# A change to a kernel

A Trainium2 kernel in Tile for eight cores. Each change is traced through the code before it is run; then its result is given, and at the end why.

## The inputs

From the reference program:

~~~python
D_MODEL = 1024
BATCH = 1
SEQ = 1024
DEPTH = 2
N_A = DEPTH // 2
N_B = DEPTH - N_A
CHUNK = 64
LEFT_CHUNKS = 8
BAND = (LEFT_CHUNKS + 1) * CHUNK
PAD = LEFT_CHUNKS * CHUNK
D_RNN = D_MODEL
LRU_BLOCKS = 8
LRU_BW = D_RNN // LRU_BLOCKS
CONV_W = 4
LRU_C = 8.0
N_HEADS = 16
HEAD_DIM = D_MODEL // N_HEADS
MAX_REL = 2 * CHUNK
MIN_REL = -(CHUNK - 1)
NREL = MAX_REL - MIN_REL + 1
D_FF = 4 * D_MODEL
EPS = 1e-6
kernel_name = 'yoco_rglru_chunk_relbias_hybrid'
_drawn_inputs = setup_float32
def setup_float32(seed: int = 0) -> dict:
    key = jax.random.key(0)
    ks = jax.random.split(key, 24)
    f32 = jnp.float32
    def nrm(k, shape, fan_in):
        return jax.random.normal(k, shape, f32) * (fan_in ** -0.5)
    def gain(k, shape):
        return 1.0 + 0.05 * jax.random.normal(k, shape, f32)
    x = jax.random.normal(ks[0], (BATCH, SEQ, D_MODEL), f32)
    a_norm = gain(ks[1], (N_A, D_MODEL))
    a_w_in = nrm(ks[2], (N_A, D_MODEL, 2 * D_RNN), D_MODEL)
    a_conv_w = nrm(ks[3], (N_A, CONV_W, D_RNN), CONV_W)
    a_conv_b = 0.01 * jax.random.normal(ks[4], (N_A, D_RNN), f32)
    a_w_gate = nrm(ks[5], (N_A, LRU_BLOCKS, LRU_BW, 2 * LRU_BW), LRU_BW)
    a_b_gate = 0.01 * jax.random.normal(ks[6], (N_A, LRU_BLOCKS, 2 * LRU_BW), f32)
    u = jax.random.uniform(ks[7], (N_A, D_RNN), f32, 0.9, 0.999)
    base = u ** (1.0 / LRU_C)
    a_lambda = jnp.log(base) - jnp.log1p(-base)
    a_w_out = nrm(ks[8], (N_A, D_RNN, D_MODEL), D_RNN)
    kv_norm = gain(ks[9], (D_MODEL,))
    w_kv = nrm(ks[10], (D_MODEL, 2 * N_HEADS * HEAD_DIM), D_MODEL)
    k_norm = gain(ks[11], (HEAD_DIM,))
    b_norm = gain(ks[12], (N_B, D_MODEL))
    b_w_q = nrm(ks[13], (N_B, D_MODEL, N_HEADS * HEAD_DIM), D_MODEL)
    b_q_norm = gain(ks[14], (N_B, HEAD_DIM))
    b_rel_bias = 0.1 * jax.random.normal(ks[15], (N_B, N_HEADS, NREL), f32)
    b_w_o = nrm(ks[16], (N_B, N_HEADS * HEAD_DIM, D_MODEL), N_HEADS * HEAD_DIM)
    mlp_norm = gain(ks[17], (DEPTH, D_MODEL))
    w_up = nrm(ks[18], (DEPTH, D_MODEL, D_FF), D_MODEL)
    w_down = nrm(ks[19], (DEPTH, D_FF, D_MODEL), D_FF)
    return {'x': x, 'a_norm': a_norm, 'a_w_in': a_w_in, 'a_conv_w': a_conv_w,
            'a_conv_b': a_conv_b, 'a_w_gate': a_w_gate, 'a_b_gate': a_b_gate,
            'a_lambda': a_lambda, 'a_w_out': a_w_out, 'kv_norm': kv_norm, 'w_kv': w_kv,
            'k_norm': k_norm, 'b_norm': b_norm, 'b_w_q': b_w_q, 'b_q_norm': b_q_norm,
            'b_rel_bias': b_rel_bias, 'b_w_o': b_w_o, 'mlp_norm': mlp_norm,
            'w_up': w_up, 'w_down': w_down}
def setup_float32(seed=0):
    import zlib
    import numpy as np
    out = dict(_drawn_inputs(seed))
    spreads = {}
    factors = {'a_b_gate': 8.0,
     'kv_norm': 5.237,
     'k_norm': 8.0,
     'b_norm': 8.0,
     'b_q_norm': 8.0,
     'b_rel_bias': 8.0}
    for name, (base, spread) in spreads.items():
        noise = np.random.default_rng([zlib.crc32(name.encode()), seed]).standard_normal(out[name].shape)
        drawn = base * np.exp(spread * noise) if base else spread * noise
        out[name] = __import__('jax').numpy.asarray(drawn.astype(out[name].dtype))
    for name, factor in factors.items():
        out[name] = (out[name] * factor).astype(out[name].dtype)
    return out
def setup_inputs():
    return {k: jnp.asarray(v).astype(jnp.bfloat16) for k, v in setup_float32(0).items()}
~~~

## The kernel

This version passes the check below.

~~~python
import numpy as np
import concourse.bass as bass
import concourse.tile as tile
from concourse import mybir
from concourse.kernels.custom_comms.operand import get_peer_info
from concourse.libnrt import ArmIdentity
F32 = mybir.dt.float32
F16 = mybir.dt.float16
BF16 = mybir.dt.bfloat16
ACTF = mybir.ActivationFunctionType
ALU = mybir.AluOpType
AX = mybir.AxisListType
ET = mybir.EngineType
ALL = ("core_a", "core_b", "hbm")
EPS = 1e-6
D = 1024
NK = 8
PIECES = [(256 * i, 256 * i + 256) for i in range(4)]
M_GROUPS = [(0, 1), (2, 3), (4, 5), (6,), (7,)]
HS = 64.0
GROUPS = [list(range(8))]
SET_LNEXP = "natural_log_exp_and_others"
SET_TANH = "exp_and_others"
SET_SQRT = "sqrt_and_others"
SET_GELU = "gelu_apprx_tanh_and_others"
PHYS = {ArmIdentity(k, n=128).logical: ArmIdentity(k, n=128).pa for k in range(128)}
def peer_mask(src, dst):
    return get_peer_info(src, dst).peer_dma_mask
def input_shard_spec():
    return {
        "a_conv_w": (None, None, ALL),
        "a_conv_b": (None, ALL),
        "a_w_gate": (None, ALL, None, None),
        "a_b_gate": (None, ALL, None),
        "a_lambda": (None, ALL),
        "b_rel_bias": (None, ALL, None),
        "w_up": (None, None, "hbm"),
        "w_down": (None, "hbm", None),
    }
def kernel(tc: tile.TileContext, ins: dict, outs: list) -> None:
    nc = tc.nc
    out = outs[0]
    V, S, G, T, Y = nc.vector, nc.scalar, nc.gpsimd, nc.tensor, nc.sync
    eye_d = nc.inline_tensor(np.eye(128, dtype=np.float16), name="eye_const")
    bias_scratch = nc.dram_tensor("bias_scratch", [2, 256], F16)
    with (
        tc.sbuf_pool(name="cst", bufs=1) as cst,
        tc.sbuf_pool(name="wp", bufs=11) as wp,
        tc.sbuf_pool(name="act", bufs=1) as act,
        tc.sbuf_pool(name="wk", bufs=3) as wk,
        tc.psum_pool(name="ps", bufs=1) as ps,
        tc.manual_schedule(engines={ET.Activation, ET.DVE, ET.PE}),
    ):
        turn_of = [0]
        def mm1(name="mm1", dt=F32, n=512, tag=None):
            if tag is None:
                tag = ("mm1", "acc")[turn_of[0] % 2]
                turn_of[0] += 1
            return ps.tile([128, n], dt, name=name, tag=tag, bufs=2)
        pb = []
        def wide_pool(first=False):
            if not first:
                pb.pop().__exit__(None, None, None)
            cm = tc.psum_pool(name="pb%d" % turn_of[0], bufs=2, reuse_waits="tile")
            pb[:] = [cm]
            wide[0] = cm.__enter__()
        wide = [None]
        def mm2(name="mm2"):
            return wide[0].tile([128, 1024], F32, name=name, tag="mm2")
        def narrow_pool():
            pb.pop().__exit__(None, None, None)
            cm = tc.psum_pool(name="pn", bufs=4, reuse_waits="tile")
            pb.append(cm)
            wide[0] = cm.__enter__()
        wide_pool(True)
        ghT = act.tile([128, 2, 8, 64], F16, name="ghT")
        xAB0 = act.tile([128, 2, 2, NK, 64], F16, name="xAB0")
        xAB1 = act.tile([128, 2, 2, NK, 64], F16, name="xAB1")
        h1 = act.tile([128, NK, 128], F16, name="h1")
        hid = act.tile([128, 2, 16, 128], F16, name="hid")
        prt0 = act.tile([128, 2, 512], F16, name="prt0")
        prt1 = act.tile([128, 2, 512], F16, name="prt1")
        k_all = act.tile([128, 8, 128], F16, name="k_all")
        q_all = act.tile([128, 8, 128], F16, name="q_all")
        v_all = act.tile([128, 8, 128], F16, name="v_all")
        o_all = act.tile([128, 2, 8, 64], F16, name="o_all")
        outg = [act.tile([128, 8, c1 - c0], BF16, name="outg%d" % i) for i, (c0, c1) in enumerate(PIECES)]
        shared = [ghT, xAB0, xAB1, prt0, prt1, k_all, q_all, v_all, o_all] + outg
        xT = wp.tile([128, NK, 512], BF16, name="xT0", tag="w"), wp.tile([128, NK, 512], BF16, name="xT1", tag="w")
        xTo = act.tile([128, NK, 128], BF16, name="xTo")
        pa_cm = tc.sbuf_pool(name="pa", bufs=1)
        pa = pa_cm.__enter__()
        win = pa.tile([128, 2, NK, 128], BF16, name="win")
        w_in = ins["a_w_in"][0].rearrange("(k p) (h n) -> p h k n", p=128, h=2)
        prowA = cst.tile([8, 128], BF16, name="prowA")
        prowC = cst.tile([8, 128], BF16, name="prowC")
        prow2 = cst.tile([34, 128], BF16, name="prow2")
        eye = cst.tile([128, 128], F16, name="eye")
        wg = pa.tile([128, 256], BF16, name="wg")
        rb = cst.tile([2, 192], BF16, name="rb")
        def rows_of(name):
            ap = ins[name]
            if name == "a_conv_w":
                return ap[0]
            if name == "a_b_gate":
                return ap[0, 0].rearrange("(g p) -> g p", p=128)
            if len(ap.shape) == 1:
                return ap.rearrange("(k p) -> k p", p=128)
            return ap.rearrange("l (k p) -> (l k) p", p=128)
        for t in range(4):
            Y.dma_start_transpose(out=xT[t // 2][:, :, 256 * (t % 2):256 * (t % 2) + 256],
                                  in_=ins["x"][0, 256 * t:256 * t + 256, :])
        G.dma_start(out=eye[:], in_=eye_d[:, :])
        G.dma_start(out=prowA[:], in_=rows_of("a_norm"))
        spid = S.partition_id()
        S.dma_start(out=win[:, 1, :, :], in_=w_in[:, 1, :, bass.ds(spid * 128, 128)])
        row = 0
        for name in ("a_conv_w", "a_conv_b", "a_b_gate", "a_lambda"):
            v = rows_of(name)
            G.dma_start(out=prowC[row:row + v.shape[0], :], in_=v)
            row += v.shape[0]
        G.dma_start(out=wg[:], in_=ins["a_w_gate"][0, 0])
        pid = Y.partition_id()
        Y.dma_start(out=win[:, 0, :, :], in_=w_in[:, 0, :, bass.ds(pid * 128, 128)])
        for h in range(2):
            Y.dma_start_transpose(out=xTo[:, :, 64 * h:64 * h + 64], in_=ins["x"][0, bass.ds(pid * 64 + 512 * h, 64), :])
        with tc.collective(
            replica_groups=GROUPS, sems=20, shared_outs=[t[:] for t in shared]
        ) as cc:
            sems = iter(cc.sems)
            def to_rank0(dst, src):
                sem = next(sems)
                for arm in tc.SwitchCoreId([ET.Pool], n=128):
                    rank = arm.logical % 8
                    root = PHYS[arm.logical - rank]
                    if rank:
                        mask = peer_mask(arm.pa, root)
                        cc.remote_dma(dst[:, rank, :], src, remote_sem=sem, pid=root.pnc, routing_id=root.rid,
                                      dma_engine_mask=mask)
                    else:
                        inc = 0
                        for r in range(1, 8):
                            inc += bin(peer_mask(PHYS[arm.logical + r], root)).count("1")
                        cc.wait_inc(sem, inc, acquire=[dst[:, 1:8, :]])
            def all2all(dst, src):
                sem = next(sems)
                inc = cc.remote_dma_broadcast_einops(dst, src, remote_sem=sem, rearrange="R p S f -> S p R f")
                cc.wait_inc(sem, inc, acquire=[dst])
            def to_peer(dst, src):
                sem = next(sems)
                for arm in tc.SwitchCoreId([ET.Pool], n=128):
                    cc.remote_dma(dst, src, remote_sem=sem, pid=arm.pa.pnc ^ 1, routing_id=arm.pa.rid,
                                  dma_engine_mask=0xFFFF)
                cc.wait_inc(sem, 16, acquire=[dst])
            stream = []
            def after(inst, earlier):
                tc.add_manual_dep(inst.ins, earlier.ins.name,
                                  mybir.DependencyInfo(mybir.DependencyClass.Sync, mybir.DependencyReason.DATA),
                                  reason="weights are loaded between the exchanges")
            def piece(t, ap, gate=None):
                i = Y.dma_start(out=t, in_=ap)
                if gate is not None:
                    after(i, gate)
                if len(stream) >= 2:
                    after(i, stream[-2])
                stream.append(i)
            def chunk(name, ap, gate=None):
                t = wp.tile(list(ap.shape), BF16, name=name, tag="w")
                piece(t[:], ap, gate)
                return t
            def chunks(name, aps, gate=None):
                return [chunk("%s%d" % (name, i), a, gate if i == 0 else None) for i, a in enumerate(aps)]
            def rows4(w):
                r = w.rearrange("(c j p) n -> c p j n", p=128, j=4)
                return [r[i] for i in range(r.shape[0])]
            def colsw(w, n=512):
                r = w.rearrange("(k p) n -> p k n", p=128)
                return [r[:, :, n * i:n * i + n] for i in range(w.shape[1] // n)]
            w_out = chunks("wo_a", rows4(ins["a_w_out"][0]))
            up0 = chunks("up0_", colsw(ins["w_up"][0])[0:1])
            row = 0
            for name in ("mlp_norm", "kv_norm", "b_norm"):
                v = rows_of(name)
                G.dma_start(out=prow2[row:row + v.shape[0], :], in_=v)
                row += v.shape[0]
            for v in (ins["k_norm"].rearrange("(o p) -> o p", o=1), ins["b_q_norm"][:, :]):
                for h in range(2):
                    G.dma_start(out=prow2[row:row + 1, 64 * h:64 * h + 64], in_=v)
                row += 1
            G.dma_start(out=rb[:], in_=ins["b_rel_bias"][0])
            epsc = cst.tile([128, 4], F32, name="epsc")
            V.memset(epsc[:, 0:1], EPS)
            V.memset(epsc[:, 1:2], EPS / HS)
            ones = cst.tile([128, 128], F16, name="ones")
            V.memset(ones[:], 1.0)
            onesD = cst.tile([128, 128], BF16, name="onesD")
            V.memset(onesD[:], 1.0 / D)
            bones = cst.tile([128, 128], BF16, name="bones")
            V.memset(bones[:], 0.0)
            V.memset(bones[0:64, 0:64], 1.0)
            V.memset(bones[64:128, 64:128], 1.0)
            rx = cst.tile([2, 256], F16, name="rx")
            V.memset(rx[:], 0.0)
            recp = pa.tile([128, 3 + D], F16, name="recp")
            V.memset(recp[:, 0:3], 0.0)
            winS = pa.tile([128, 2, NK, 128], F16, name="winS")
            cdg = pa.tile([128, 4, 128], BF16, name="cdg")
            gm = pa.tile([128, D], F16, name="gm")
            rsb = pa.tile([128, D], F32, name="rsb")
            cv = pa.tile([128, D], F16, name="cv")
            tr = pa.tile([128, D], F32, name="tr")
            ti = pa.tile([128, D], F32, name="ti")
            aa = pa.tile([128, D], F32, name="aa")
            th = tr
            hh = pa.tile([128, D], F32, name="hh")
            a2 = hh
            gl = pa.tile([128, D], F16, name="gl")
            gh = pa.tile([128, D], F16, name="gh")
            halves = [slice(0, 512), slice(512, 1024)]
            S.preload_act_table_set(SET_LNEXP)
            eyeD = cst.tile([128, 128], F32, name="eyeD")
            V.tensor_scalar(out=eyeD[:], in0=eye[:], scalar1=1.0 / D, scalar2=None, op0=ALU.mult)
            an_b = cst.tile([128, NK], BF16, name="an_b")
            def win_scale(eng, h, k0, k1):
                eng.tensor_tensor(out=winS[:, h, k0:k1], in0=win[:, h, k0:k1],
                                  in1=an_b[:, k0:k1].unsqueeze(2).to_broadcast([128, k1 - k0, 128]), op=ALU.mult)
            def gram(h, p=None, cs_=range(4)):
                p = mm1("gram") if p is None else p
                for c in cs_:
                    cs = slice(128 * c, 128 * c + 128)
                    for k in range(NK):
                        T.matmul(p[:, cs], lhsT=xT[h][:, k, cs], rhs=xT[h][:, k, cs],
                                 start=(k == 0), stop=(k == NK - 1), skip_group_check=True)
                return p
            def gram_diag(h, p):
                V.tensor_tensor(out=gm[:, halves[h]].rearrange("p (c t) -> p c t", c=4),
                                in0=p[:].rearrange("p (c t) -> p c t", c=4),
                                in1=eyeD[:].unsqueeze(1).to_broadcast([128, 4, 128]), op=ALU.mult)
            def row_rstd(h):
                sl = halves[h]
                p = mm1("msq")
                T.matmul(p[:], lhsT=ones[:], rhs=gm[:, sl], start=True, stop=True)
                S.activation(out=rsb[:, sl], in_=p[:], func=ACTF.Ln, bias=epsc[:, 0:1])
                S.activation(out=rsb[:, sl], in_=rsb[:, sl], func=ACTF.Exp, scale=-0.5)
            def proj_in(p, h, part, ks):
                for k in ks:
                    T.matmul(p[:], lhsT=winS[:, part, k, :], rhs=xT[h][:, k, :], start=(k == 0), stop=(k == NK - 1))
            def rec_evac(h, p, a=0, w=512):
                V.tensor_tensor(out=recp[:, 3 + 512 * h + a:3 + 512 * h + a + w], in0=p[:, a:a + w],
                                in1=rsb[:, 512 * h + a:512 * h + a + w], op=ALU.mult)
            def conv(h, a=0, w=512):
                p = mm1("cv%d" % h)
                s0 = 512 * h + a
                for k in range(4):
                    T.matmul(p[:, 0:w], lhsT=cdg[:, k, :], rhs=recp[:, s0 + k:s0 + k + w],
                             start=(k == 0), stop=(k == 3))
                V.tensor_scalar(out=cv[:, s0:s0 + w], in0=p[:, 0:w], scalar1=cb, scalar2=None, op0=ALU.add)
            def gates(h):
                p = mm2("gt%d" % h)
                for g in range(2):
                    T.matmul(p[:, 512 * g:512 * g + 512], lhsT=wg[:, 128 * g:128 * g + 128], rhs=cv[:, halves[h]],
                             start=True, stop=True)
                return p
            def gate_act(h, pg):
                sl = halves[h]
                S.activation(out=tr[:, sl], in_=pg[:, 0:512], func=ACTF.Tanh, scale=0.5, bias=hbg[:, 0:1])
                S.activation(out=aa[:, sl], in_=tr[:, sl], func=ACTF.Exp, scale=nk4[:], bias=nk4[:])
                S.activation(out=th[:, sl], in_=tr[:, sl], func=ACTF.Tanh, scale=k4[:], bias=k4[:])
                S.activation(out=ti[:, sl], in_=pg[:, 512:1024], func=ACTF.Tanh, scale=0.5, bias=hbg[:, 1:2])
            def decay(h):
                sl = halves[h]
                V.tensor_tensor(out=a2[:, sl], in0=aa[:, sl], in1=aa[:, sl], op=ALU.mult)
                V.scalar_tensor_tensor(out=th[:, sl], in0=a2[:, sl], scalar=1.0, in1=th[:, sl], op0=ALU.add, op1=ALU.mult)
            def drive(h):
                sl = halves[h]
                V.scalar_tensor_tensor(out=ti[:, sl], in0=ti[:, sl], scalar=1.0, in1=cv[:, sl], op0=ALU.add, op1=ALU.mult)
            def warm_up(n):
                p = mm1("warm")
                for _ in range(n):
                    T.matmul(p[:], lhsT=ones[:], rhs=ones[:].unsqueeze(1).to_broadcast([128, 4, 128]), start=True, stop=True)
            warm_up(8)
            g0 = gram(0, None, range(2))
            pp = mm1("ppA")
            T.matmul(pp[:, 0:8], lhsT=prowA[:], rhs=eye[0:8, 0:8], start=True, stop=True)
            V.tensor_copy(out=an_b[:], in_=pp[:, 0:8])
            warm_up(5)
            win_scale(V, 1, 0, 8)
            gram(0, g0, range(2, 4))
            gram_diag(0, g0)
            pp = mm1("ppC")
            T.matmul(pp[:, 0:8], lhsT=prowC[:], rhs=eye[0:8, 0:8], start=True, stop=True)
            pc = cst.tile([128, 8], F32, name="pc")
            V.tensor_copy(out=pc[:], in_=pp[:, 0:8])
            cw, cb, bg, lam = pc[:, 0:4], pc[:, 4:5], pc[:, 5:7], pc[:, 7:8]
            lt = cst.tile([128, 8], F32, name="lt")
            S.activation(out=lt[:, 0:1], in_=lam, func=ACTF.Abs)
            S.activation(out=lt[:, 1:2], in_=lt[:, 0:1], func=ACTF.Exp, scale=-1.0)
            V.tensor_scalar(out=lt[:, 2:3], in0=lt[:, 1:2], scalar1=1.0, scalar2=None, op0=ALU.add)
            S.activation(out=lt[:, 3:4], in_=lt[:, 2:3], func=ACTF.Ln)
            V.tensor_scalar(out=lt[:, 3:4], in0=lt[:, 3:4], scalar1=1e-30, scalar2=None, op0=ALU.add)
            V.tensor_scalar(out=lt[:, 2:3], in0=lt[:, 2:3], scalar1=-1.0, scalar2=1e-30, op0=ALU.add, op1=ALU.add)
            V.reciprocal(out=lt[:, 2:3], in_=lt[:, 2:3])
            V.tensor_tensor(out=lt[:, 3:4], in0=lt[:, 3:4], in1=lt[:, 2:3], op=ALU.mult)
            V.tensor_tensor(out=lt[:, 3:4], in0=lt[:, 3:4], in1=lt[:, 1:2], op=ALU.mult)
            V.tensor_scalar(out=lt[:, 4:5], in0=lam, scalar1=-1.0, scalar2=0.0, op0=ALU.mult, op1=ALU.max)
            V.tensor_tensor(out=lt[:, 4:5], in0=lt[:, 4:5], in1=lt[:, 3:4], op=ALU.add)
            k4 = cst.tile([128, 1], F32, name="k4")
            nk4 = cst.tile([128, 1], F32, name="nk4")
            V.tensor_scalar(out=k4[:], in0=lt[:, 4:5], scalar1=4.0, scalar2=None, op0=ALU.mult)
            V.tensor_scalar(out=nk4[:], in0=lt[:, 4:5], scalar1=-4.0, scalar2=None, op0=ALU.mult)
            r0 = mm1("rec0")
            proj_in(r0, 0, 1, range(0, 5))
            row_rstd(0)
            proj_in(r0, 0, 1, range(5, NK))
            for k in range(4):
                V.tensor_scalar(out=cdg[:, k, :], in0=eye[:], scalar1=cw[:, k:k + 1], scalar2=None, op0=ALU.mult)
            hbg = cst.tile([128, 2], F32, name="hbg")
            V.tensor_scalar(out=hbg[:], in0=bg, scalar1=0.5, scalar2=None, op0=ALU.mult)
            g1 = gram(1)
            rec_evac(0, r0)
            gram_diag(1, g1)
            conv(0)
            win_scale(V, 0, 0, 8)
            row_rstd(1)
            S.preload_act_table_set(SET_TANH)
            r1 = mm1("rec1")
            proj_in(r1, 1, 1, range(0, NK))
            pg0 = gates(0)
            gate_act(0, pg0)
            rec_evac(1, r1, 0, 256)
            rec_evac(1, r1, 256, 256)
            gp0 = mm1("gate0")
            proj_in(gp0, 0, 0, range(0, 1))
            conv(1, 0, 256)
            conv(1, 256, 256)
            proj_in(gp0, 0, 0, range(1, 4))
            pg1 = gates(1)
            proj_in(gp0, 0, 0, range(4, NK))
            gp1 = mm1("gate1")
            proj_in(gp1, 1, 0, range(NK))
            def keep_warm(rhs, n):
                p = mm1("warm")
                for _ in range(n):
                    T.matmul(p[:], lhsT=eye[:], rhs=rhs, start=True, stop=True)
            def gate_in(h, p):
                V.tensor_tensor(out=gl[:, halves[h]], in0=p[:], in1=rsb[:, halves[h]], op=ALU.mult)
            def scan(h):
                sl = halves[h]
                V.tensor_tensor(out=ti[:, sl], in0=th[:, sl], in1=ti[:, sl], op=ALU.mult)
                V.tensor_tensor_scan(out=hh[:, sl], data0=aa[:, sl], data1=ti[:, sl],
                                     initial=0.0 if h == 0 else hcar[:], op0=ALU.mult, op1=ALU.add)
            def sqrt(h):
                S.preload_act_table_set(SET_SQRT)
                S.activation(out=th[:, halves[h]], in_=th[:, halves[h]], func=ACTF.Sqrt, scale=0.25)
                S.preload_act_table_set(SET_GELU)
            def gated(h):
                sl = halves[h]
                S.activation(out=gl[:, sl], in_=gl[:, sl], func=ACTF.Gelu_apprx_tanh)
                c0, c1, c2 = 512 * h, 512 * h + 192, 512 * h + 512
                G.tensor_tensor(out=gh[:, c0:c1], in0=hh[:, c0:c1], in1=gl[:, c0:c1], op=ALU.mult)
                return V.tensor_tensor(out=gh[:, c1:c2], in0=hh[:, c1:c2], in1=gl[:, c1:c2], op=ALU.mult)
            sent = [None]
            def out_proj(w, src, res, dst, xAB, gain, h, eng):
                t = slice(64 * h, 64 * h + 64)
                for g in range(2):
                    ms = slice(4 * g, 4 * g + 4)
                    p = mm1("op")
                    for j in range(4):
                        m = 4 * g + j
                        for s in range(8):
                            T.matmul(p[:, 64 * j:64 * j + 64], lhsT=w[s // 4][:, s % 4, 128 * m:128 * m + 128],
                                     rhs=src[:, h, s, :], start=(s == 0), stop=(s == 7), skip_group_check=True)
                    yield
                    V.tensor_tensor(out=dst[:, ms, t], in0=p[:, 0:256].rearrange("p (m t) -> p m t", m=4),
                                    in1=res[:, ms, t], op=ALU.add)
                    sent[0] = eng.tensor_tensor(out=xAB[:, h, 0, ms, :], in0=dst[:, ms, t],
                                    in1=gain[:, ms].unsqueeze(2).to_broadcast([128, 4, 64]), op=ALU.mult)
                    yield
                to_peer(xAB[:, h, 1].rearrange("p k t -> p (k t)"), xAB[:, h, 0].rearrange("p k t -> p (k t)"))
            def k_outer(p, n, ks, lhsT, rhs, w=128, last=True):
                for i, k in enumerate(ks):
                    for j in range(n):
                        T.matmul(p[:, w * j:w * j + w], lhsT=lhsT(j, k), rhs=rhs(k), start=(i == 0 and j == 0),
                                 stop=(last and i == len(ks) - 1), skip_group_check=True)
            def mlp_up(up, xAB, h, j, r=None, dve=True):
                p = mm1("up")
                n = 2 if r is None else 1
                rs = slice(0, 2) if r is None else slice(r, r + 1)
                k_outer(p, 4, range(NK), lambda f, k: up[j][:, k, 128 * f:128 * f + 128],
                        lambda k: xAB[:, h, rs, k, :], w=64 * n)
                o = hid[:, rs, 4 * j:4 * j + 4, 64 * h:64 * h + 64].rearrange("p r f t -> p f r t")
                r_ = wk.tile([128, 512], F16, name="relu", tag="relu")
                i_ = S.activation(out=r_[:, 0:256 * n], in_=p[:, 0:256 * n], func=ACTF.Relu)
                rv = r_[:, 0:256 * n].rearrange("p (f r t) -> p f r t", f=4, r=n)
                (V if dve else G).tensor_tensor(out=o, in0=rv, in1=rv, op=ALU.mult)
                return i_
            def run(*gens):
                for g in gens:
                    for _ in g:
                        pass
            decay(0)
            drive(0)
            gate_in(0, gp0)
            sqrt(0)
            scan(0)
            hcar = pa.tile([128, 1], F32, name="hcar")
            V.tensor_copy(out=hcar[:], in_=hh[:, 511:512])
            g0_ = gated(0)
            S.preload_act_table_set(SET_TANH)
            pp = mm1("pp2")
            T.matmul(pp[:, 0:34], lhsT=prow2[:], rhs=eye[0:34, 0:34], start=True, stop=True)
            pc2 = cst.tile([128, 34], F32, name="pc2")
            V.tensor_copy(out=pc2[:], in_=pp[:, 0:34])
            kvn, bn, gkq = pc2[:, 16:24], pc2[:, 24:32], pc2[:, 32:34]
            mn = cst.tile([128, 16], F32, name="mn")
            V.tensor_scalar(out=mn[:], in0=pc2[:, 0:16], scalar1=HS ** -0.5, scalar2=None, op0=ALU.mult)
            gate_in(1, gp1)
            gate_act(1, pg1)
            keep_warm(cv[:, 0:512], 9)
            all2all(ghT[:, 0], gh[:, halves[0]].rearrange("p (s t) -> p s t", s=8))
            up0.append(chunk("up0_1", colsw(ins["w_up"][0])[1], g0_))
            w_up2 = colsw(ins["w_up"][0])[2]
            t_up2 = wp.tile(list(w_up2.shape), BF16, name="up0_2", tag="w")
            up0.append(t_up2)
            piece(t_up2[:, 0:4, :], w_up2[:, 0:4, :])
            op0 = out_proj(w_out, ghT, xTo, h1, xAB0, mn, 0, G)
            next(op0)
            next(op0)
            next(op0)
            V.tensor_tensor(out=a2[:, halves[1]], in0=aa[:, halves[1]], in1=aa[:, halves[1]], op=ALU.mult)
            next(op0)
            V.scalar_tensor_tensor(out=th[:, halves[1]], in0=a2[:, halves[1]], scalar=1.0, in1=th[:, halves[1]],
                                   op0=ALU.add, op1=ALU.mult)
            drive(1)
            run(op0)
            piece(t_up2[:, 4:8, :], w_up2[:, 4:8, :], sent[0])
            sqrt(1)
            scan(1)
            g1_ = gated(1)
            S.preload_act_table_set(SET_LNEXP)
            all2all(ghT[:, 1], gh[:, halves[1]].rearrange("p (s t) -> p s t", s=8))
            up0.append(chunk("up0_3", colsw(ins["w_up"][0])[3], g1_))
            pa_cm.__exit__(None, None, None)
            late_cm = tc.sbuf_pool(name="late", bufs=1, reuse_waits="tile")
            late = late_cm.__enter__()
            def gain_mul(m, o, i_, g):
                if m % 2 == 0:
                    S.activation(out=o, in_=i_, func=ACTF.Copy, scale=g)
                else:
                    V.tensor_scalar(out=o, in0=i_, scalar1=g, scalar2=None, op0=ALU.mult)
            def squares(hT, name, eng):
                sq = late.tile([128, NK, 128], BF16, name="sq_" + name, tag="sqh")
                for a, b in ((0, 4), (4, 6), (6, 8)):
                    eng.tensor_tensor(out=sq[:, a:b, :], in0=hT[:, a:b, :], in1=hT[:, a:b, :], op=ALU.mult)
                return sq
            def meansq_row(sq):
                p = mm1("ms")
                for k in range(NK):
                    T.matmul(p[:, 0:128], lhsT=onesD[:], rhs=sq[:, k, :], start=(k == 0), stop=(k == NK - 1))
                return p
            def meansq_col(sq):
                p = mm1("msc")
                for k in range(NK):
                    T.matmul(p[:, 0:1], lhsT=sq[:, k, :], rhs=onesD[:, 0:1], start=(k == 0), stop=(k == NK - 1))
                return p
            def mlp_scale(p, n):
                s = late.tile([128, 128], F32, name="msc", tag="msc")
                S.activation(out=s[:, 0:n], in_=p[:, 0:n], func=ACTF.Ln, scale=1.0 / HS, bias=epsc[:, 1:2])
                S.activation(out=s[:, 0:n], in_=s[:, 0:n], func=ACTF.Exp, scale=-1.0)
                return s
            mlp_up(up0, xAB0, 0, 0, 0)
            mlp_up(up0, xAB0, 0, 1, 0)
            mlp_up(up0, xAB0, 0, 0, 1)
            mlp_up(up0, xAB0, 0, 1, 1)
            run(out_proj(w_out, ghT, xTo, h1, xAB0, mn, 1, V))
            gates_at = {"mlp0": sent[0]}
            sqh = squares(h1, "h1", V)
            mlp_up(up0, xAB0, 0, 2)
            rfar = cst.tile([2, 1], F32, name="rfar")
            V.tensor_copy(out=rfar[:], in_=rb[:, 191:192])
            V.tensor_scalar(out=rx[:, 0:192], in0=rb[:], scalar1=rfar[:], scalar2=None, op0=ALU.subtract)
            G.dma_start(out=bias_scratch[:, :], in_=rx[:])
            brev = cst.tile([128, 192], F16, name="brev")
            for h in range(2):
                src = bias_scratch[h:h + 1, :]
                ov = bass.AP(src.tensor, src.offset, [[1, 64], [1, 192]])
                G.dma_start(out=brev[64 * h:64 * h + 64, :], in_=ov)
            mlp_up(up0, xAB0, 1, 0, 0)
            mlp_up(up0, xAB0, 1, 1, 0)
            st = {}
            st["s"] = mlp_scale(meansq_row(sqh), 128)
            mlp_up(up0, xAB0, 1, 0, 1)
            mlp_up(up0, xAB0, 1, 1, 1)
            mlp_up(up0, xAB0, 1, 2)
            mlp_up(up0, xAB0, 0, 3)
            mlp_up(up0, xAB0, 1, 3)
            dn0 = chunks("dn0_", rows4(ins["w_down"][0]), gates_at["mlp0"])
            wkv = chunks("wkv", colsw(ins["w_kv"]))
            wq = chunks("wq", colsw(ins["b_w_q"][0]))
            wo = chunks("wo_b", rows4(ins["b_w_o"][0]))
            qbd = late.tile([128, 16, 128], F16, name="qbd")
            obd = late.tile([128, 16, 128], F16, name="obd")
            Pbuf = late.tile([128, 6, 640], F16, name="Pbuf")
            for t in (qbd, obd, Pbuf):
                V.memset(t[:], 0.0)
            snd = late.tile([128, 2, 512], F16, name="snd", tag="snd", bufs=2)
            def dn_w(m, f):
                return dn0[f // 4][:, f % 4, 128 * m:128 * m + 128]
            for n in range(2):
                pB = mm1("dnB")
                k_outer(pB, 4, range(16), lambda j, f: dn_w(4 * n + j, f), lambda f: hid[:, 1, f, :])
                S.activation(out=snd[:, n, :], in_=pB[:], func=ACTF.Copy)
                to_peer(prt0[:, n, :], snd[:, n, :])
            hp = late.tile([128, NK, 128], F32, name="hp", tag="hp")
            for n in range(2):
                V.tensor_tensor(out=hp[:, 4 * n:4 * n + 4, :], in0=prt0[:, n, :].rearrange("p (m t) -> p m t", m=4),
                                in1=st["s"][:].unsqueeze(1).to_broadcast([128, 4, 128]), op=ALU.mult)
                V.tensor_tensor(out=hp[:, 4 * n:4 * n + 4, :], in0=hp[:, 4 * n:4 * n + 4, :],
                                in1=h1[:, 4 * n:4 * n + 4, :], op=ALU.add)
            h2 = late.tile([128, NK, 128], F16, name="h2")
            hk = late.tile([128, NK, 128], F16, name="hk")
            hq = late.tile([128, NK, 128], F16, name="hq")
            sc = st["s"]
            for ms in M_GROUPS:
                n = len(ms)
                pA = mm1("dnA")
                for j, m in enumerate(ms):
                    o = pA[:, 128 * j:128 * j + 128]
                    for f in range(16):
                        T.matmul(o, lhsT=dn_w(m, f), rhs=hid[:, 0, f, :], start=(f == 0), stop=(f == 15), skip_group_check=True)
                t = wk.tile([128, 2, 128], F32, name="mo", tag="mo")
                V.tensor_tensor(out=t[:, 0:n, :], in0=pA[:, 0:128 * n].rearrange("p (m t) -> p m t", m=n),
                                in1=sc[:].unsqueeze(1).to_broadcast([128, n, 128]), op=ALU.mult)
                V.tensor_tensor(out=h2[:, ms[0]:ms[0] + n, :], in0=t[:, 0:n, :], in1=hp[:, ms[0]:ms[0] + n, :], op=ALU.add)
                for m in ms:
                    gain_mul(m, hk[:, m, :], h2[:, m, :], kvn[:, m:m + 1])
            for m in range(NK):
                gain_mul(m, hq[:, m, :], h2[:, m, :], bn[:, m:m + 1])
            sq2 = squares(h2, "h2", G)
            Q_PARTS = [(0, 4), (4, 6), (6, 8)]
            def proj_T(hx, w, name, parts, mid):
                ps_ = []
                for i, (m0, m1) in enumerate(parts):
                    p = mm1(name)
                    ps_.append(p)
                    for q in range(4):
                        for k in (2 * q, 2 * q + 1):
                            for m in range(m0, m1):
                                T.matmul(p[:, 128 * (m - m0):128 * (m - m0) + 128],
                                         lhsT=w[m // 4][:, k, 128 * (m % 4):128 * (m % 4) + 128], rhs=hx[:, k, :],
                                         start=(k == 0 and m == m0), stop=(k == NK - 1), skip_group_check=True)
                        mid(i, q, ps_)
                return ps_
            def add_eps(sq, n):
                V.tensor_tensor(out=sq[:], in0=sq[:], in1=ebc[:].unsqueeze(1).to_broadcast([128, n, 128]), op=ALU.add)
            def head_sq(p, name, i, n, eps=False):
                sq = late.tile([128, n, 128], BF16, name="sq" + name, tag="sqn%d" % i)
                S.activation(out=sq[:].rearrange("p s t -> p (s t)"), in_=p[:, 0:128 * n], func=ACTF.Square)
                if eps:
                    add_eps(sq, n)
                return sq
            def head_norm(p, sq, dst, gcol, m0, m1, pe_eps=False):
                n = m1 - m0
                pn = mm2("hn")[:, 0:128 * n]
                T.matmul(pn, lhsT=bones[:], rhs=sq[:], start=True, stop=not pe_eps)
                if pe_eps:
                    T.matmul(pn, lhsT=bones[:], rhs=ebc[:].unsqueeze(1).to_broadcast([128, n, 128]), start=False, stop=True)
                r = wk.tile([128, 512], F32, name="hr", tag="hr", bufs=2)
                S.activation(out=r[:, 0:128 * n], in_=pn, func=ACTF.Ln)
                S.activation(out=r[:, 0:128 * n], in_=r[:, 0:128 * n], func=ACTF.Exp, scale=-0.5)
                V.scalar_tensor_tensor(out=dst[:, m0:m1, :].rearrange("p s t -> p (s t)"),
                                       in0=p[:, 0:128 * n], scalar=gk[:, gcol:gcol + 1], in1=r[:, 0:128 * n],
                                       op0=ALU.mult, op1=ALU.mult)
            bias = cst.tile([128, 192], F16, name="bias")
            V.tensor_copy(out=bias[:], in_=brev[:, ::-1])
            eye2 = cst.tile([128, 64], F16, name="eye2")
            V.tensor_tensor(out=eye2[:], in0=eye[:, 0:64], in1=eye[:, 64:128], op=ALU.add)
            gk = cst.tile([128, 2], F32, name="gk")
            V.tensor_scalar(out=gk[:, 0:1], in0=gkq[:, 0:1], scalar1=8.0, scalar2=None, op0=ALU.mult)
            V.tensor_copy(out=gk[:, 1:2], in_=gkq[:, 1:2])
            ks = late.tile([128, 8, 128], F16, name="ks")
            qs = late.tile([128, 8, 128], F16, name="qs")
            vs = late.tile([128, 8, 128], F16, name="vs")
            ebc = late.tile([128, 128], BF16, name="ebc")
            rstd = late.tile([128, 1], F32, name="rstd")
            def spread_q():
                for g in range(4):
                    for h in range(2):
                        (V if g < 2 else G).tensor_copy(
                            out=qbd[64 * h:64 * h + 64, 4 * g:4 * g + 4, 64 * h:64 * h + 64],
                            in_=q_all[64 * h:64 * h + 64, 4 * (g % 2):4 * (g % 2) + 4, 64 * (g // 2):64 * (g // 2) + 64])
            sqk, sqq = [], []
            pm = mm2("ms")
            def row_stats():
                for k in range(NK):
                    T.matmul(pm[:, 0:128], lhsT=onesD[:], rhs=sq2[:, k, :], start=(k == 0), stop=(k == NK - 1))
                for k in range(NK):
                    T.matmul(pm[:, 512:513], lhsT=sq2[:, k, :], rhs=onesD[:, 0:1], start=(k == 0), stop=(k == NK - 1))
                V.tensor_scalar(out=ebc[:], in0=pm[:, 0:128], scalar1=EPS, scalar2=EPS * EPS, op0=ALU.mult, op1=ALU.add)
            def k_mid(n, q, p):
                if q == 3:
                    sqk.append(head_sq(p[n], "k", n, 4, eps=(n == 1)))
                if (n, q) == (1, 1):
                    row_stats()
                    add_eps(sqk[0], 4)
            kp = proj_T(hk, wkv[0:2], "kp", [(0, 4), (4, 8)], k_mid)
            def q_mid(n, q, p):
                if (n, q) in ((0, 0), (0, 2)):
                    head_norm(kp[q // 2], sqk[q // 2], ks, 0, 2 * q, 2 * q + 4)
                    if q == 2:
                        all2all(k_all[:], ks[:])
                if q == 3:
                    sqq.append(head_sq(p[n], "q", n, Q_PARTS[n][1] - Q_PARTS[n][0]))
                if (n, q) == (2, 1):
                    head_norm(p[0], sqq[0], qs, 1, 0, 4, pe_eps=True)
            qp = proj_T(hq, wq, "qp", Q_PARTS, q_mid)
            for n in range(2):
                vp = mm1("vp")
                for k in range(NK):
                    T.matmul(vp[:], lhsT=hk[:, k, :], rhs=wkv[2 + n][:, k, :], start=(k == 0), stop=(k == NK - 1))
                    if (n, k) == (0, 1):
                        head_norm(qp[1], sqq[1], qs, 1, 4, 6, pe_eps=True)
                    if (n, k) == (0, 3):
                        head_norm(qp[2], sqq[2], qs, 1, 6, 8, pe_eps=True)
                        all2all(q_all[:], qs[:])
                        S.activation(out=rstd[:], in_=pm[:, 512:513], func=ACTF.Ln, bias=epsc[:, 0:1])
                        S.activation(out=rstd[:], in_=rstd[:], func=ACTF.Exp, scale=-0.5)
                if n == 1:
                    spread_q()
                S.activation(out=vs[:, 4 * n:4 * n + 4, :].rearrange("p s t -> p (s t)"), in_=vp[:], func=ACTF.Copy,
                             scale=rstd[:])
            all2all(v_all[:], vs[:])
            v2 = late.tile([128, 8, 130], F16, name="v2")
            V.memset(v2[:, :, 128:130], 1.0)
            def spread_v():
                vv = v_all[:].rearrange("p (b j) f -> p j b f", j=2)
                for hf, j, eng in ((0, 0, V), (0, 1, V), (1, 0, G), (1, 1, G)):
                    eng.tensor_copy(out=v2[64 * j:64 * j + 64, 4 * hf:4 * hf + 4, 0:128], in_=vv[64 * hf:64 * hf + 64, j, :, :])
            oT = late.tile([128, 16, 64], F16, name="oT")
            spans = []
            for c in range(16):
                m = c // 2
                bs = max(0, m - 4)
                spans.append((bs, m - bs + 1, (max(0, c - 8) - 2 * bs) * 64, (c + 1 - 2 * bs) * 64))
            O_GROUPS = {0: 3, 3: 3, 6: 2, 8: 3, 11: 3, 14: 2}
            PT_DVE = (0, 1, 2, 3, 5, 7, 9, 11, 13, 14)
            Ps, PTs, ops = {}, {}, {}
            def scores(c):
                bs, nb, lo, hi = spans[c]
                if c == 0:
                    narrow_pool()
                if c == 8:
                    wide_pool()
                sp = wide[0].tile([128, 512], F32, name="sp", tag="sp") if c < 8 else mm2("sp")
                b0 = max(hi - 192, lo)
                half = 64 * (8 - 2 * bs)
                for (x0, x1) in ((lo, min(hi, 512)), (512, hi)):
                    if x1 <= x0:
                        continue
                    y0 = max(x0, b0)
                    parts = [(a, b) for a, b in ((x0, min(x1, half)), (max(x0, half), x1)) if a < b]
                    for i, (a, b) in enumerate(parts):
                        ca, cb_ = 2 * bs + a // 64, 2 * bs + b // 64
                        hf = ca // 8
                        T.matmul(sp[:, a:b], lhsT=qbd[:, c, :], rhs=k_all[:, ca - 8 * hf:cb_ - 8 * hf, 64 * hf:64 * hf + 64],
                                 start=(i == 0), stop=(y0 >= x1 and i == len(parts) - 1), skip_group_check=True)
                    if y0 < x1:
                        T.matmul(sp[:, y0:x1], lhsT=eye[:], rhs=bias[:, 192 - (hi - y0):192 - (hi - x1)],
                                 start=False, stop=True, skip_group_check=True)
                nm = wk.tile([128, 1], F32, name="nm", tag="nm", bufs=4)
                V.tensor_reduce(out=nm[:], in_=sp[:, lo:hi], axis=AX.X, op=ALU.max, negate=True)
                P = Pbuf[:, c // 2 % 2 + (0 if c % 2 == 0 else 2 if c < 9 else 4), :]
                e = S.activation(out=P[:, lo:hi], in_=sp[:, lo:hi], func=ACTF.Exp, bias=nm[:])
                if c == 0:
                    gates_at["attn"] = e
                Ps[c] = P
            def transposes(c):
                bs, nb, lo, hi = spans[c]
                P = Ps[c]
                pt = mm1("pt", F16, 1024, tag="mm1")
                for b in range(nb):
                    T.transpose(pt[:, 128 * b:128 * b + 128], P[:, 128 * b:128 * b + 128], eye[:])
                PT = wk.tile([128, 640], F16, name="PT", tag="PT", bufs=4)
                if c in PT_DVE:
                    V.tensor_copy(out=PT[:, 0:128 * nb], in_=pt[:, 0:128 * nb])
                else:
                    S.activation(out=PT[:, 0:128 * nb], in_=pt[:, 0:128 * nb], func=ACTF.Copy)
                PTs[c] = PT
            def weighted(c):
                bs, nb, lo, hi = spans[c]
                if c in O_GROUPS:
                    ops[0] = mm1("op", tag="acc"), c, O_GROUPS[c]
                op, c0, n = ops[0]
                for b in range(nb):
                    T.matmul(op[:, 129 * (c - c0):129 * (c - c0) + 129], lhsT=PTs[c][:, 128 * b:128 * b + 128],
                             rhs=v2[:, bs + b, 0:129], start=(b == 0), stop=(b == nb - 1), skip_group_check=True)
                if c == c0 + n - 1:
                    ov = op[:, 0:129 * n].rearrange("p (c t) -> p c t", c=n)
                    sm = wk.tile([128, 3], F32, name="sm", tag="sm")
                    V.reciprocal(out=sm[:, 0:n], in_=ov[:, :, 128])
                    for h in range(2):
                        rows = slice(64 * h, 64 * h + 64)
                        V.tensor_tensor(out=obd[rows, c0:c + 1, rows], in0=ov[rows, :, rows],
                                        in1=sm[rows, 0:n].unsqueeze(2).to_broadcast([64, n, 64]), op=ALU.mult)
            def turn(c0, n):
                p = mm1("ot", tag="acc")
                for c in range(n):
                    T.matmul(p[:, 64 * c:64 * c + 64], lhsT=obd[:, c0 + c, :], rhs=eye2[:], start=True, stop=True,
                             skip_group_check=True)
                return S.activation(out=oT[:, c0:c0 + n, :], in_=p[:, 0:64 * n].rearrange("p (c t) -> p c t", c=n), func=ACTF.Copy)
            h3 = h1
            def send_first():
                e = turn(0, 8)
                all2all(o_all[:, 0], oT[:, 0:8, :])
                dn1.append(chunk("dn1_0", w_dn1[0], e))
            dn1, w_dn1 = [], rows4(ins["w_down"][1])
            op1 = out_proj(wo, o_all, h2, h3, xAB1, mn[:, 8:16], 0, V)
            up1 = []
            extra = {
                "loads": lambda: up1.extend(chunks("up1_", colsw(ins["w_up"][1]), gates_at["attn"])),
                "send": send_first,
                "op": lambda: (next(op1), next(op1), next(op1)),
                "op2": lambda: (run(op1), dn1.append(chunk("dn1_1", w_dn1[1], sent[0]))),
                "up0": lambda: mlp_up(up1, xAB1, 0, 0, 0, False),
                "up1": lambda: mlp_up(up1, xAB1, 0, 1, 0, False),
                "v": spread_v,
            }
            ORDER = """S0 loads S1 S2 S3 T0 S4 T1 S5 T2 v S6 T3 S7 T4 W0 W1 S8 T5 W2 S9 T6 W3 W4 S10 T7 W5 S11 T8 W6 S12 T9 W7 S13 T10 W8 S14 send T11 W9 S15 T12 W10 op op2 T13 W11 W12 up0 T14 T15 W13 up1 W14
                       W15"""
            steps = {"S": scores, "T": transposes, "W": weighted}
            for o in ORDER.split():
                if o in extra:
                    extra[o]()
                else:
                    steps[o[0]](int(o[1:]))
            mlp_up(up1, xAB1, 0, 0, 1, False)
            e = turn(8, 8)
            all2all(o_all[:, 1], oT[:, 8:16, :])
            dn1.append(chunk("dn1_2", w_dn1[2], e))
            mlp_up(up1, xAB1, 0, 1, 1)
            mlp_up(up1, xAB1, 0, 2)
            run(out_proj(wo, o_all, h2, h3, xAB1, mn[:, 8:16], 1, V))
            dn1.append(chunk("dn1_3", w_dn1[3], sent[0]))
            sq3 = squares(h3, "h3", V)
            mlp_up(up1, xAB1, 0, 3)
            mlp_up(up1, xAB1, 1, 0, 0)
            mlp_up(up1, xAB1, 1, 1, 0)
            res = late.tile([128, D], F16, name="res")
            st["c"] = mlp_scale(meansq_col(sq3), 1)
            pr = mm2("res")
            for k in range(NK):
                T.matmul(pr[:, 128 * k:128 * k + 128], lhsT=h3[:, k, :], rhs=eye[:], start=True, stop=True,
                         skip_group_check=True)
            S.activation(out=res[:], in_=pr[:], func=ACTF.Copy)
            mlp_up(up1, xAB1, 1, 0, 1)
            mlp_up(up1, xAB1, 1, 1, 1)
            mlp_up(up1, xAB1, 1, 2)
            mlp_up(up1, xAB1, 1, 3)
            snd = late.tile([128, 2, 512], F16, name="snd", tag="snd", bufs=2)
            pBs = [mm1("dnB") for n in range(2)]
            for fs in (range(12), range(12, 16)):
                for n in range(2):
                    for f in fs:
                        T.matmul(pBs[n][:], lhsT=hid[:, 1, f, :], rhs=dn1[f // 4][:, f % 4, 512 * n:512 * n + 512],
                                 start=(f == 0), stop=(f == 15))
            for n in range(2):
                S.activation(out=snd[:, n, :], in_=pBs[n][:], func=ACTF.Copy)
                to_peer(prt1[:, n, :], snd[:, n, :])
            res2 = late.tile([128, NK, 128], F32, name="res2", tag="hp")[:].rearrange("p m t -> p (m t)")
            for n in range(2):
                cs = slice(512 * n, 512 * n + 512)
                V.scalar_tensor_tensor(out=res2[:, cs], in0=prt1[:, n, :], scalar=st["c"][:, 0:1], in1=res[:, cs],
                                       op0=ALU.mult, op1=ALU.add)
            for n, (c0, c1) in enumerate(PIECES):
                p = mm1("dnA")
                w = c1 - c0
                for f in range(16):
                    T.matmul(p[:, 0:w], lhsT=hid[:, 0, f, :], rhs=dn1[f // 4][:, f % 4, c0:c1], start=(f == 0), stop=(f == 15))
                V.scalar_tensor_tensor(out=outg[n][:, 0, :], in0=p[:, 0:w], scalar=st["c"][:, 0:1],
                                       in1=res2[:, c0:c1], op0=ALU.mult, op1=ALU.add)
                to_rank0(outg[n], outg[n][:, 0, :])
                with tc.If(pid == 0):
                    for h in range(2):
                        Y.dma_start(out=out[0][512 * h:512 * h + 512, c0:c1].rearrange("(r p) f -> p r f", p=64),
                                    in_=outg[n][64 * h:64 * h + 64])
            pb.pop().__exit__(None, None, None)
            late_cm.__exit__(None, None, None)
~~~

## The check

Each version is built for the chip and then run in the instruction-level simulator with its race detector on. The run must end, and the outputs must be finite and agree with the reference within bounds. A version can fail by a data race, a semaphore race, a deadlock, NaN or inf, wrong values, a read of memory that it has not written, or a refusal by the build. The simulator fills memory that was never written with NaN and refuses most reads of bytes that still belong to an earlier tile. Tile gives a tile its slot at its first write; tiles of one tag take their slots in the order in which the code first writes them, while other ready work may be reordered; a deadlock over slots is found when the kernel is built.

## Change 1, to the kernel above

~~~diff
--- before.py
+++ after.py
@@ -49,30 +49,20 @@
         tc.sbuf_pool(name="act", bufs=1) as act,
         tc.sbuf_pool(name="wk", bufs=3) as wk,
         tc.psum_pool(name="ps", bufs=1) as ps,
+        tc.psum_pool(name="pb", bufs=1) as pb,
         tc.manual_schedule(engines={ET.Activation, ET.DVE, ET.PE}),
     ):
-        turn_of = [0]
+        turn_of = [0, 0]
         def mm1(name="mm1", dt=F32, n=512, tag=None):
             if tag is None:
                 tag = ("mm1", "acc")[turn_of[0] % 2]
                 turn_of[0] += 1
             return ps.tile([128, n], dt, name=name, tag=tag, bufs=2)
-        pb = []
-        def wide_pool(first=False):
-            if not first:
-                pb.pop().__exit__(None, None, None)
-            cm = tc.psum_pool(name="pb%d" % turn_of[0], bufs=2, reuse_waits="tile")
-            pb[:] = [cm]
-            wide[0] = cm.__enter__()
-        wide = [None]
         def mm2(name="mm2"):
-            return wide[0].tile([128, 1024], F32, name=name, tag="mm2")
-        def narrow_pool():
-            pb.pop().__exit__(None, None, None)
-            cm = tc.psum_pool(name="pn", bufs=4, reuse_waits="tile")
-            pb.append(cm)
-            wide[0] = cm.__enter__()
-        wide_pool(True)
+            turn_of[1] += 1
+            return pb.tile([128, 1024], F32, name=name, offset=4096 * (turn_of[1] % 2))
+        def mm_bank(i, name):
+            return pb.tile([128, 512], F32, name=name, offset=2048 * i)
         ghT = act.tile([128, 2, 8, 64], F16, name="ghT")
         xAB0 = act.tile([128, 2, 2, NK, 64], F16, name="xAB0")
         xAB1 = act.tile([128, 2, 2, NK, 64], F16, name="xAB1")
@@ -647,11 +637,7 @@
             Ps, PTs, ops = {}, {}, {}
             def scores(c):
                 bs, nb, lo, hi = spans[c]
-                if c == 0:
-                    narrow_pool()
-                if c == 8:
-                    wide_pool()
-                sp = wide[0].tile([128, 512], F32, name="sp", tag="sp") if c < 8 else mm2("sp")
+                sp = mm_bank((c + 2) % 4, "sp") if c < 8 else mm2("sp")
                 b0 = max(hi - 192, lo)
                 half = 64 * (8 - 2 * bs)
                 for (x0, x1) in ((lo, min(hi, 512)), (512, hi)):
@@ -783,5 +769,4 @@
                     for h in range(2):
                         Y.dma_start(out=out[0][512 * h:512 * h + 512, c0:c1].rearrange("(r p) f -> p r f", p=64),
                                     in_=outg[n][64 * h:64 * h + 64])
-            pb.pop().__exit__(None, None, None)
             late_cm.__exit__(None, None, None)
~~~

### Trace

1. The hunks in order:
 - The pool `pb` becomes one PSUM pool, `bufs=1`, entered beside `ps`. `turn_of` gains a second counter.
 - `wide_pool`, `narrow_pool` and the `wide` list go. `mm2` now takes `[128, 1024]` F32 at `offset=4096 * (turn_of[1] % 2)`. `mm_bank(i)` takes `[128, 512]` F32 at `offset=2048 * i`.
 - `scores` drops both pool switches. For c < 8 it uses `mm_bank((c + 2) % 4, "sp")`, and from c = 8 it uses `mm2`.
 - The last `pb.pop().__exit__` goes.

2. Space and names. `ps` holds tags `mm1` and `acc`, two buffers each of 512 F32 (or 1024 F16), 2048 bytes: four banks. The `pb` offsets reach 4096 + 4096 = 8192 bytes: four banks. The sum is 16 KiB, exactly the eight banks the Trainium skill's PSUM page gives each partition. Every offset is a multiple of 2048, so each output of up to 512 F32 starts inside one bank. No remaining line uses `wide`, and the removed final exit belonged to a list that no longer exists. The `with` closes `pb`, and space closes if the offsets define the extent.

3. The placement of every `mm2` call, with the counter raised before use:
 - `gates(0)`: count 1, offset 4096.
 - `gates(1)`: count 2, offset 0.
 - `pm = mm2("ms")`: count 3, offset 4096. The call precedes the K projection.
 - `head_norm` for kp[0]: count 4, offset 0.
 - `head_norm` for kp[1]: count 5, offset 4096.
 - `head_norm` for qp[0], qp[1], qp[2]: counts 6, 7, 8, offsets 0, 4096, 0.
 - `scores` 8 to 15: counts 9 to 16, starting at 4096. `res`: count 17, offset 4096.

4. Gate tiles. `gates(0)` and `gates(1)` occupy different halves. `gate_act(1, pg1)` reads the second long before `pm` is first written, and `gate_act(0, pg0)` reads the first earlier still. `pm` at 4096 follows `pg0`, whose readers are all earlier on ACT. This reuse closes.

5. The score tiles. c = 0 takes bank 2, c = 1 bank 3, c = 2 bank 0, c = 3 bank 1, then the cycle repeats: c = 4 bank 2, c = 7 bank 1. c = 8 has count 9, so it covers banks 2 and 3, last held by c = 4 and c = 5. c = 9 covers banks 0 and 1, held by c = 6 and c = 7. Each previous holder's max and Exp stand earlier in program order, so waiting for them cannot loop. c = 0 follows count 7 and c = 2 follows count 8, and both tiles' Ln reads are earlier. For c < 8, nb is at most 4 and hi at most 512, so the bank suffices: at c = 7, m = 3, bs = 0, hi = 8 × 64 = 512. The score rotation holds.

6. How long does `pm` live? `row_stats` writes `pm[:, 0:128]` and `pm[:, 512:513]` at `k_mid` (1, 1). `ebc` is read from `pm[:, 0:128]` there. The second column is read only at (n, k) = (0, 3) of the V projection: `S.activation(out=rstd[:], in_=pm[:, 512:513], func=ACTF.Ln, ...)`. By then counts 4 to 8 have all been issued. So `pm` is live across five `hn` tiles, two of which (counts 5 and 7) sit at offset 4096, the offset of `pm`.

7. Do the bytes collide? `hn` is allocated as 1024 F32, 4096 to 8191, but used as `[:, 0:128 * n]` with n at most 4: bytes 4096 to 6143, bank 2. `pm[:, 512:513]` lies at 4096 + 2048 = 6144, bank 3. The matmul start clears only its own bank's bits, as the Trainium skill's PSUM page states. So the data of the late column would survive physically; no value is overwritten. `pm[:, 0:128]` is overwritten, but its only reader, `ebc`, comes before and is an input to the K norm chain.

8. Ownership is by tile, however. A release depends on all accessors of a tile, and a new tile gets its place at its first write. The `hn` tile of count 5 claims 4096 to 8191, overlapping `pm`. Its first write is `T.matmul(pn, lhsT=bones[:], ...)` in `q_mid(0, 2)`. The release of `pm` needs the `rstd` Ln, which on ACT stands after count 5's own `S.activation(out=r..., in_=pn, func=ACTF.Ln)`.

9. Can that order bend? `tc.manual_schedule(engines={ET.Activation, ET.DVE, ET.PE})` keeps ACT and PE in written order. The PE matmul of count 5 would wait for the `rstd` Ln. That Ln waits behind count 5's Ln on ACT, which waits for the matmul. That is a cycle on every schedule if the overlap waits on the whole tile.

10. Why does the old code escape this? Its pool had two slots taken from whichever was free: `pm` kept one and every `hn` took the other after the previous `hn` was read. The fixed parity replaces that free choice and sends count 5 onto the slot still held. The same holds for count 7, also before the `rstd` read in program order.

11. Alternative outcomes. If overlap at explicit offsets is ordered by touched bytes only, step 7 says the values survive and the kernel passes. If a new tile took the bytes without waiting, the `rstd` read would touch bytes claimed by another tile. The printed lines do not show how `offset` treats a live overlap.

12. Later tiles. `res` at count 17 covers 4096 to 8191, last used by count 15 (c = 14), whose Exp is long past. Its eight 128-column writes touch two banks. This one closes.

13. Weighing: the one place where a live tile is overlapped is `pm` against the `hn` of count 5. Under whole-tile release it is a certain cycle between PE and ACT, found at build. Byte-wise tracking is the only route to a pass. The forecast is a deadlock over the slot.

Verdict before the run: it deadlocks (chance of passing: 32 in 100).

### Result

The version deadlocked.

~~~text
concourse.bass_interp.DeadlockException: Deadlock detected!
Tile hn_2048 (needed by I-2049, InstMatmult from kernel.py::555) is waiting for a slot of tag 'offset=4096 bytes=4096 bufs=1 align_bytes=32' of pool 'pb' (bufs=1); all of that tag's slots are held by ms_1927.
If the tiles on a line above must be live at the same time, raise bufs= for their tag or give some of them another tag.
If tiles on the same bytes must be live at the same time, give one of them other bytes, for example with offset= or a larger ring window.
Core 0, ins I-2051, InstActivation from kernel.py::559 deadlocked waiting for instruction I-2049, InstMatmult from kernel.py::555 to complete in instruction I-2051
Core 0, ins I-2052, InstActivation from kernel.py::560 deadlocked waiting for instruction I-2051, InstActivation from kernel.py::559 to complete in instruction I-2052
Core 0, ins I-2053, InstTensorScalarPtr from kernel.py::561 deadlocked waiting for instruction I-2052, InstActivation from kernel.py::560 to complete in instruction I-2053
Core 0, ins I-2054, InstRemoteDMABroadcastHostgenTriggerAnt from kernel.py::137 deadlocked waiting for instruction I-2053, InstTensorScalarPtr from kernel.py::561 to complete in instruction I-2054
Core 0, ins I-2055, InstRemoteWaitInc from kernel.py::138 deadlocked waiting for instruction I-2054, InstRemoteDMABroadcastHostgenTriggerAnt from kernel.py::137 to complete in instruction I-2055
Core 0, ins I-2056, InstMatmult from kernel.py::539 deadlocked waiting for instruction I-2049, InstMatmult from kernel.py::555 to start in instruction I-2056
Core 0, ins I-2057, InstMatmult from kernel.py::539 deadlocked waiting for instruction I-2056, InstMatmult from kernel.py::539 to start in instruction I-2057
Core 0, ins I-2058, InstMatmult from kernel.py::539 deadlocked waiting for instruction I-2056, InstMatmult from kernel.py::539 to start in instruction I-2058
Core 0, ins I-2059, InstMatmult from kernels/t
~~~

## Trying a fix

Steps 6 to 10 found this fault. Tile `hn_2048` is the count 5 tile, needed by matmul I-2049; `ms_1927` is `pm`, holding offset 4096 until the late `rstd` Ln. I-2051 is count 5's own Ln. Every `hn` needs bytes outside `pm`, counts 5 and 7 alike.

~~~diff
--- before.py
+++ after.py
@@ -552,5 +552,6 @@
             def head_norm(p, sq, dst, gcol, m0, m1, pe_eps=False):
                 n = m1 - m0
-                pn = mm2("hn")[:, 0:128 * n]
+                turn_of[1] += 1
+                pn = mm_bank(turn_of[1] % 2, "hn")[:, 0:128 * n]
                 T.matmul(pn, lhsT=bones[:], rhs=sq[:], start=True, stop=not pe_eps)
                 if pe_eps:
~~~

Counts 4 to 8 now take banks 0, 1, 0, 1, 0, each 512 F32, while `pm` keeps banks 2 and 3. Each bank's previous reader, a gate Tanh or an `hn` Ln, stands earlier on ACT. The counter still advances, so scores and `res` keep their places, and the total stays eight banks. Score 0 waits for the `rstd` Ln, which precedes it. The remaining risk is a later fault that the deadlock hid, which seems small. Chance of passing: 90 in 100.

The patched version passed the check.

The run confirms that `hn` tiles in banks 0 and 1 end the wait on `pm`, and that no second fault was hidden; the patched version was not run on a chip. The patch cures the fault. It keeps fixed offsets and gives up only the full-width `hn` tile, whose upper bank was never used.

## Why change 1 failed

The deciding rule is that a tile placed by `offset` waits, at its first write, for the last use of each earlier-written tile whose bytes it overlaps; the message shows `hn_2048` waiting in this way for `ms_1927`. The last use of `pm`, the `rstd` Ln, stands on ACT behind count 5's own Ln, so the wait closes a cycle. The failing `mm2` chooses that range by call count alone, whatever is still live there. In the starting kernel, `bufs=2` let `pm` keep one slot while each `hn` took the other, so no `hn` had to wait for `pm`.

On a chip. The build stops while the instructions are being ordered, so no program exists and nothing reaches a chip.

The trace in hindsight. The forecast was right, and steps 6, 8 and 9 decided it.

Step 13 is false in "the one place where a live tile is overlapped is `pm` against the `hn` of count 5". Count 7 also lands at 4096 before the `rstd` read, as steps 6 and 10 say, so there are two places. The patched version has neither.

Step 11 left open how `offset` treats a live overlap. The message settles it: the slot is held as a whole tile, so the disjoint bytes found in step 7 (4096 to 6143 against 6144) could not save the build.

To carry over. When a rotating pool is replaced by fixed offsets chosen by call parity, list for each tile the calls made between its first write and its last read, and check that none of them lands on its bytes while an in-order engine puts that last read behind the new tile's own work.
